# A change to a kernel

A Trainium2 kernel in raw Bass. Each change is traced through the code before it is run; then its result is given, and at the end why.

## The inputs

From the reference program:

~~~python
D_MODEL = 1024
BATCH = 1
SEQ = 256
DEPTH = 1
GRID_W = 64
CTX_LEN = 256
HEAD_DIM = 64
NA_HEADS = 8
NA_WIN_R = 8
NA_WIN_C = 16
GQA_HEADS = 8
GQA_KV_HEADS = 2
Q_BLOCK = 128
ROPE_THETA = 10000.0
N_EXPERTS = 32
TOP_K = 4
D_FF = D_MODEL
SWIGLU_LIMIT = 7.0
SWIGLU_ALPHA = 1.702
EXPERT_BLOCK = 128
NORM_EPS = 1e-6
NA_WIDTH = NA_HEADS * HEAD_DIM
GQA_WIDTH = GQA_HEADS * HEAD_DIM
GQA_KV_WIDTH = GQA_KV_HEADS * HEAD_DIM
IN_SPLITS = (NA_WIDTH, NA_WIDTH, GQA_KV_WIDTH, GQA_KV_WIDTH, NA_WIDTH, GQA_WIDTH, D_MODEL, D_MODEL)
KV_COLS = 2 * NA_WIDTH + 2 * GQA_KV_WIDTH
IN_COLS = sum(IN_SPLITS)
CHUNK = 64
GLA_HEADS = 4
GLA_DK = 64
GLA_DV = 128
GLA_LOWRANK = 16
GLA_TAU = 16.0
FOX_HEADS = 8
FOX_HD = 64
D_FF_2 = 2816
CONV_W = 3
EPS = 1e-6
GLA_WIDTH = GLA_HEADS * GLA_DV
FOX_WIDTH = FOX_HEADS * FOX_HD
IN_COLS_2 = sum(IN_SPLITS_2)
IN_OFFSETS = tuple(int(v) for v in np.cumsum(IN_SPLITS_2)[:-1])
_drawn_inputs = setup_inputs
def setup_inputs(seed=0):
    out = dict(first_inputs(seed))
    for name, value in second_inputs(seed + 1).items():
        if name != "x":
            out[name + "_2"] = value
    return out
def setup_inputs(seed=0):
    import zlib
    import numpy as np
    out = dict(_drawn_inputs(seed))
    spreads = {}
    factors = {'g_post_ffn': 2.977,
     'rpb': 3.609,
     'g_qnorm': 4.543,
     'g_knorm': 4.834,
     'b_router': 2.822,
     'b_gu': 6.633,
     'b_dn': 8.0,
     'norm_mix_g_2': 3.873,
     'gla_alpha_b_2': 3.783,
     'gla_out_norm_g_2': 8.0,
     'fox_q_norm_g_2': 8.0,
     'fox_k_norm_g_2': 8.0,
     'gate_b_2': 3.987,
     'norm_ffn_g_2': 12.512,
     'conv_b_2': 17.303,
     'norm_final_g_2': 7.811}
    for name, (base, spread) in spreads.items():
        noise = np.random.default_rng([zlib.crc32(name.encode()), seed]).standard_normal(out[name].shape)
        drawn = base * np.exp(spread * noise) if base else spread * noise
        out[name] = __import__('jax').numpy.asarray(drawn.astype(out[name].dtype))
    for name, factor in factors.items():
        out[name] = (out[name] * factor).astype(out[name].dtype)
    return out
~~~

## The kernel

This version passes the check below. Parts that the changes do not touch are left out, as marked.

~~~python
from contextlib import ExitStack
import concourse.bass as bass
import numpy as np
from concourse import mybir
F32 = mybir.dt.float32
I32 = mybir.dt.int32
ALU = mybir.AluOpType
ACT = mybir.ActivationFunctionType
AX = mybir.AxisListType
P = 128
D = 1024
KD = D // P
# ... lines 13 to 16 left out
DH = 64
# ... lines 18 to 27 left out
RING = 6
# ... lines 29 to 103 left out
HEAD1 = 2 + 2 + 2 + 2
FIRST_PAIRS = 2
# ... lines 106 to 112 stand in the diff
N_STREAM2 = 10 + 2 + 2 + 11 + 6
FIRST_MOD = [0, 1, 4, 5]
# ... lines 115 to 119 left out
FOX_STEPS = 8
PARTS = list(range(11)) + [12, 13, 11] + [14, 15, 16, 17, 19, 18] + [20, 23, 21, 22]
MEANS = [0, 1, 2, 3, 4, 6, 5, 7, 8, 9, 10, 11]
def two_blocks(nc, A, out):
    with ExitStack() as ctx:
# ... lines 125 to 142 left out
        PB = [ctx.enter_context(nc.psum_tensor(f"proj{i}", [P, 512], F32)) for i in range(4)]
# ... lines 144 to 146 left out
        def region(at, *dims, parts=P):
            n = int(np.prod(dims))
            assert at + n <= ARENA
            v = arena[0:parts, at:at + n]
            if len(dims) == 2:
                v = v.rearrange("p (a b) -> p a b", b=dims[1])
            elif len(dims) == 3:
                v = v.rearrange("p (a b c) -> p a b c", b=dims[1], c=dims[2])
            return v
# ... lines 156 to 196 left out
        mergedT = region(4096, KD, T)
        gain1 = region(10240, D)
# ... lines 199 to 206 left out
        scaled_mix = region(7168, TT, 512)
# ... lines 208 to 322 left out
        landed = [sem(f"slot_landed{i}") for i in range(RING)]
# ... lines 324 to 337 left out
        bank_done = sem("bank_done")
# ... lines 339 to 374 left out
        merged_ready = sem("merged_ready")
# ... lines 376 to 383 left out
        part_sq = sem("half_token_squares_ready")
# ... lines 385 to 398 left out
        y_weights = sem("pair_and_output_weight_sums_ready")
        y_tokens = sem("pair_and_output_token_sums_ready")
        y_added = sem("pair_and_output_product_added")
# ... lines 402 to 404 left out
        half_copied = sem("pair_product_copied")
# ... lines 406 to 479 left out
        N1 = len(stream1)
        used1 = [None] * 21
        for n, at in enumerate(FIRST_MOD):
            used1[at] = (mod_slots, n + 1)
        for at, used in zip(IN_SLOT, ((bank_done, 4), (bank_done, 6), (half_done, 7), (half_done, 14),
                                      (bank_done, HEAD1))):
            used1[at] = used
        for n, at in enumerate(GATE_SLOT):
            used1[at] = (gate_done, 4 * n + 4 if n < 2 else WHOLE_GATES + 7 * (n - 1))
        for n, at in enumerate(MOD_SLOT):
# ... lines 490 to 497 stand in the diff
        last1 = [max(n for n in range(N1) if n % RING == s) for s in range(RING)]
        stream2 = [A["stream2"][n] for n in range(N_STREAM2)]
# ... lines 500 to 512 left out
        def slot(n, *dims):
            v = ring[:, n % RING, 0:int(np.prod(dims))]
            return v.rearrange("p (k c) -> p k c", c=dims[1])
# ... lines 516 to 543 left out
        def pair_weight(g, k_half, h):
            return slot(PAIR_SLOTS[g][h], KD, 512)[:, 4 * k_half:4 * k_half + 4, :]
        def up_half(bank_):
            return bank_[:, 0:T].rearrange("p (c t) -> p c t", c=2)
        def up_block(n, k_half, j):
            W = slot(UP0 + n, KD, 512).rearrange("p k (c j f) -> p k c j f", c=2, j=2)
# ... lines 550 to 555 stand in the diff
        def early_weight(q, k_half, h):
            return slot(GATE_SLOT[2 + q], KD, 512)[:, 4 * k_half:4 * k_half + 4, 256 * h:256 * h + 256]
# ... lines 558 to 578 left out
        def half_of(h):
            return slice(512 * h, 512 * h + 512)
# ... lines 581 to 584 left out
        def _(sp):
            def load(n):
                if n >= RING:
                    sp.wait_ge(*used1[n - RING])
                size = int(np.prod(shape1[n])) // (2 if n == IN_SLOT[1] else 1)
                sp.dma_start(ring[:, n % RING, 0:size], stream1[n][:, 0:size]).then_inc(landed[n % RING], 16)
# ... lines 591 to 594 left out
            sp.dma_start(xtok[:], A["xtok"]).then_inc(x_in, 16)
            sp.dma_start(ctok, A["ctxtok"]).then_inc(ctx_in, 16)
# ... lines 597 to 600 left out
            def first_turn(s):
                if s:
                    sp.wait_ge(landed[s], landed_before[s])
                sp.dma_start(wheel(s), part_of(slice(0, 1), s)).then_inc(landed[s] if s else first_landed, 16)
            def second_turn(s):
                sp.wait_ge(landed[s], LANDED_FIRST)
                sp.dma_start(wheel(RING + s), part_of(slice(1, 2), s)).then_inc(landed[s], 16)
            first_turn(2)
            for s, part_ in ((1, 4), (2, 5)):
                sp.wait_ge(*used1[last1[s]])
                first_turn(part_)
            sp.wait_ge(pv_done, PAIRS)
# ... lines 613 to 623 stand in the diff
                sp.wait_ge(up_slot, RING + s - AHEAD + 1)
                second_turn(s)
            sp.wait_ge(route_dve, 5)
            n_items = sp.value_load(table[0:1, T_ITEMS:T_ITEMS + 1], min_val=NE, max_val=ITEMS - 1)
            n_turns = sp.value_load(table[0:1, T_TURNS:T_TURNS + 1], min_val=NE, max_val=NE + 1)
            def later_turn(g, place):
                e = sp.value_load(table[0:1, bass.ds(g + T_EXPERT, 1)], min_val=0, max_val=NE - 1)
                last = sp.snap(g * 16 + (LANDED_FIRST - 16))
                for s in range(RING):
# ... lines 633 to 636 left out
                    sp.wait_ge(up_slot, used)
                    sp.wait_ge(landed[s], last)
                    sp.dma_start(wheel(place_of(place, s)), part_of(bass.ds(e, 1), s)).then_inc(landed[s], 16)
# ... lines 640 to 647 left out
            for n in range(N2):
                if n < RING:
                    sp.wait_ge(up_slot, n_items * RING + (n + 1))
                else:
                    sp.wait_ge(*used2[n - RING])
                size = int(np.prod(shape2[n]))
                sp.dma_start(ring[:, n % RING, 0:size], stream2[n][:, 0:size]).then_inc(landed2[n % RING], 16)
            for tt in range(TT):
                for made, h in ((final_ready, LATE[tt]), (final_early, 1 - LATE[tt])):
                    sp.wait_ge(made, tt + 1)
# ... lines 658 to 669 left out
        def _(act):
            n_step = [0]
            def step(ins):
                n_step[0] += 1
                ins.then_inc(act_step, 1)
                act.wait_ge(act_step, n_step[0])
# ... lines 676 to 742 left out
            for tt in range(TT):
                act.wait_ge(heads_turned, tt + 1)
                nc.scalar.activation(qbT[:, tt], AS[tt][:, :].rearrange("p (a b) -> p a b", b=P), ACT.Copy,
                                     scale=DH ** -0.5).then_inc(heads_copied, 1)
# ... lines 747 to 777 left out
            for w in range(PAIRS):
# ... lines 779 to 787 left out
                if w < WHOLE_GATES:
                    act.wait_ge(gate_done, w + 1)
                    nc.scalar.activation(gates[:, w, :], PB[w % 2][:, 0:T], ACT.Tanh, scale=0.5).then_inc(gate_free, 1)
# ... lines 791 to 807 left out
            act.dma_start(gain1, mod_dram[0, :].partition_broadcast(P)).then_inc(gain1_in, 16)
# ... lines 809 to 811 left out
                act.dma_start(bgu[64 * n:64 * n + NE, :], A["b_gu"][:, n * D:n * D + D]).then_inc(bgu_in, 16)
# ... lines 813 to 825 stand in the diff
                act.wait_ge(mean_ready, MEANS.index(n) + 1)
                nc.scalar.activation(tok_r[:, n:n + 1], mean_ms[:, n:n + 1], ACT.Sqrt, bias=C("eps"))\
# ... lines 828 to 837 stand in the diff
            def copy_x_turned(c):
                act.wait_ge(x_turned, c + 1)
                nc.scalar.activation(hT[:, 4 * (c % 2):4 * (c % 2) + 4, tile_of(c // 2)],
# ... lines 841 to 848 stand in the diff
            copy_x_turned(0)
# ... lines 850 to 862 left out
            nc.scalar.activation(xg[:, 256:512], PB[0][:, 0:256], ACT.Copy).then_inc(xg_half, 1)
# ... lines 864 to 868 left out
            def expert_item(i, last=False):
# ... lines 870 to 873 left out
                nc.scalar.activation(esig, glu, ACT.Tanh, scale=0.5 * 1.702).then_inc(esig_ready, 1)
# ... lines 875 to 880 left out
                nc.scalar.activation(SelWT, PT[:, 0:T], ACT.Copy).then_inc(selwt_c, 1)
# ... lines 882 to 963 left out
            nc.scalar.activation(osq, og, ACT.Square).then_inc(gla_act, 1)
            pair_copy(1, 4, PB[0], fv[:, 1, :])
            act.wait_ge(gla_dve, 7)
            nc.scalar.activation(gla_ms, gla_ms, ACT.Sqrt, scale=1.0 / P, bias=C("eps")).then_inc(gla_act, 1)
# ... lines 968 to 970 left out
            def gate_tanh(g, h, dst, src):
                for c in range(2):
                    f = 4 * g + 2 * h + c
                    ins = nc.scalar.activation(dst[:, c, :], src[:, c, :], ACT.Tanh, scale=0.5,
                                               bias=half_gate_b[:, f:f + 1])
                return ins
            def gate_copies(g):
                first, _, third = gate_banks(g)
                for n, bank_, tt, h in ((1, first, 0, 0), (3, third, 1, 1), (4, first, 1, 0)):
# ... lines 980 to 988 stand in the diff
            def fox_tile_out(tt):
                act.wait_ge(pv_done, PAIRS + 4 * tt + 4)
                nc.scalar.activation(ofT[:, :, tt * P:tt * P + P], AO[:, :].rearrange("p (a b) -> p a b", b=P),
                                     ACT.Copy).then_inc(att_tile, 1)
            for w in range(FOX_STEPS):
                n = P * (w // 4 + 1)
                for j in range(2):
# ... lines 996 to 998 left out
                    nc.scalar.activation(Pm2[:, w % 2, j, 0:n], AS[j][:, 0:n], ACT.Exp,
# ... lines 1000 to 1006 stand in the diff
                if w == 7:
                    for tt in range(TT):
                        ev2(ogT[:, :, tt * P:tt * P + P], view=P)
# ... lines 1010 to 1016 left out
                nc.scalar.activation(PT2[:, w % 2, :, 0:n], PT[:, :].rearrange("p (a b) -> p a b", b=T)[:, :, 0:n],
                                     ACT.Copy).then_inc(fox_copied, 1)
# ... lines 1019 to 1028 left out
            def last_tap(s, j):
# ... lines 1030 to 1033 left out
                nc.scalar.activation(cv2[:, s % 2, j, :], up_raw[s % 2][:, 0, j, :], ACT.Identity,
                                     scale=col("conv_w", 2 * F2T + ft), bias=col("conv_b", ft)).then_inc(up_tap, 1)
            def gelu_parts(s):
                cv, ge = cv2[:, s % 2], ge2[:, s % 2]
                act.wait_ge(ffn_gate, 2 * s + 1)
                nc.scalar.activation(ge, cv, ACT.Square, scale=0.044715 ** 0.5).then_inc(ffn_act, 1)
# ... lines 1040 to 1061 left out
            def scale_early(tt):
# ... lines 1063 to 1065 left out
                nc.scalar.activation(final[:, tt, half_of(h)], final[:, tt, half_of(h)], ACT.Copy,
                                     scale=tok_r[:, 10 + tt:11 + tt]).then_inc(final_early, 1)
# ... lines 1068 to 1077 left out
        def _(dve):
            V = nc.vector
            n_step = [0]
            def step(ins):
                n_step[0] += 1
                ins.then_inc(dve_step, 1)
                dve.wait_ge(dve_step, n_step[0])
# ... lines 1085 to 1135 left out
            def mod_tile(m, j):
                n = MOD_SLOT[m]
                dve.wait_ge(landed[n % RING], 16 * (n // RING + 1))
                W = slot(n, 4, D)
# ... lines 1140 to 1310 left out
            def early_gate(w):
# ... lines 1312 to 1328 left out
                if w == 9:
                    V.tensor_tensor(tok_s3, h_block(0, 0), h_block(0, 1), ALU.subtract).then_inc(y_tokens, 1)
                    dve.wait_ge(y_tokens, 4 + 2)
                    V.tensor_tensor(tok_s4, h_block(1, 0), tok_s2, ALU.subtract).then_inc(y_tokens, 1)
# ... lines 1333 to 1354 left out
            def merge(B0, done, freed, freed0, ga, gb, dst, ready, between=None):
                for j in range(KD):
                    B = B0 + j
                    dve.wait_ge(done, B + 1)
# ... lines 1359 to 1361 left out
                    V.tensor_tensor(dst[:, j, :], ga(j), gb(j), ALU.add).then_inc(ready, 1)
                    if between is not None:
# ... lines 1364 to 1373 stand in the diff
            V.memset(POSI, 0.0)
            V.memset(WI, 0.0)
# ... lines 1376 to 1381 left out
            def token_mean(n):
                dve.wait_ge(part_sq, 1 + max(PARTS.index(2 * n), PARTS.index(2 * n + 1)))
# ... lines 1384 to 1421 left out
            def expert_one_hot(at):
                V.tensor_copy(OHb[0:NE, :], OH[:, at].to_broadcast([NE, CAP]))
# ... lines 1424 to 1440 stand in the diff
            top_logits(0)
            dve.wait_ge(x_turned, 4)
# ... lines 1443 to 1450 left out
            one_hot(0, slice(0, 1)).then_inc(sel_first, 1)
            dve.wait_ge(route_pe, 1)
            positions(1)
            one_hot(1, slice(0, 1)).then_inc(sel_ready, 1)
# ... lines 1455 to 1578 left out
            dve.wait_ge(part_sq, 11)
# ... lines 1580 to 1584 left out
            dve.wait_ge(part_sq, 14)
# ... lines 1586 to 1603 left out
            def pair_second_sum(g):
                dve.wait_ge(half_done, 14 + 7 * g + 1)
# ... lines 1606 to 1639 stand in the diff
            dve.wait_ge(gla_pe, 3)
            zf = Z[:, 512:528].rearrange("p (t h) -> p t h", h=NH)
# ... lines 1642 to 1675 left out
            for n in range(1, 3):
# ... lines 1677 to 1681 left out
                    step(ins)
# ... lines 1683 to 1689 stand in the diff
                f3 = fsq.rearrange("p t (h d) -> p (t h) d", d=DH)
# ... lines 1691 to 1735 left out
            def gate_sums_ahead(g):
# ... lines 1737 to 1739 left out
                V.tensor_tensor(gate_weight(g, 0, 1), gate_weight(g, 0, 1), gate_weight(g, 0, 0), ALU.subtract)\
# ... lines 1741 to 1747 stand in the diff
                dve.wait_ge(gate_done, GATES1 + 7 * g + 2)
# ... lines 1749 to 1755 stand in the diff
                first, _, third = gate_banks(g)
# ... lines 1757 to 1797 left out
            dve.wait_ge(gate_free, PAIRS + 2 * FOX_STEPS)
# ... lines 1799 to 1801 left out
            def output_weight_sums(j):
                k2 = slice(2 * (j % 2), 2 * (j % 2) + 2)
                if j < 2:
                    dve.wait_ge(landed2[12 % RING], land2(12))
                    dve.wait_ge(landed2[13 % RING], land2(13))
                    V.tensor_tensor(y_t[:, 0, k2], W22[:, k2], W12[:, k2], ALU.subtract).then_inc(y_weights, 1)
# ... lines 1808 to 1822 stand in the diff
                dve.wait_ge(bank_done2, Y0 + n)
                V.tensor_tensor(xtok[:, tt, half_of(h)], xtok[:, tt, half_of(h)], bank_[:, :], ALU.add)\
                 .then_inc(x_half if done else y_added, 1)
# ... lines 1826 to 1830 left out
            def normed_token(tt):
                token_mean(8 + tt)
                token_rstd(8 + tt)
                for h in range(2):
# ... lines 1835 to 1858 stand in the diff
                dve.wait_ge(actT_ready, j + 1)
# ... lines 1860 to 1862 left out
            def first_weight_sums(n):
                dve.wait_ge(landed2[(DN0 + n) % RING], land2(DN0 + n))
                W = down_pairs(n)
# ... lines 1866 to 1961 left out
            for n in range(6):
                W = down_pairs(n)
# ... lines 1964 to 1970 left out
            for n in range(6):
                W = down_pairs(n)
# ... lines 1973 to 1996 left out
        def _(pe):
# ... lines 1998 to 2025 left out
            def need(n):
                if state[0] is BANKS1:
                    pe.wait_ge(landed[n % RING], 16 * (n // RING + 1))
                else:
                    pe.wait_ge(landed2[n % RING], land2(n))
# ... lines 2031 to 2037 left out
            def tokens(W, src, tt, n=512, inside={}):
                pb = bank()
                for k in range(KD):
                    if k in inside:
                        inside[k]()
                    ins = mm(pb[:, 0:n], src[:, k, tt * P:tt * P + P], W[:, k, 0:n], start=k == 0, stop=k == KD - 1)
                ins.then_inc(state[1], 1)
            def mod_rows_of(half, slots_, pb):
                for m in slots_:
                    n = FIRST_MOD[2 * half + m]
                    need(n)
                    W = slot(n, 4, D)
# ... lines 2050 to 2293 left out
            halves = [(slice(CAP * b, CAP * b + CAP), slice(512 * b, 512 * b + 512)) for b in range(2)]
            def up_biases():
                for parts, feats in halves:
                    for n in range(2):
                        rows_ = slice(64 * n, 64 * n + 64)
# ... lines 2299 to 2313 stand in the diff
            turn_x(3)
            pe.wait_ge(ohb_ready, 1)
# ... lines 2316 to 2344 left out
            def down_biases():
                pe.wait_ge(route_dve, 5)
                for tt in range(TT):
                    for h in range(2):
                        mm(PB[2 * tt + h][:, :], wT[:, tile_of(tt)], bdn[:, half_of(h)], start=True, stop=False,
                           skip_group_check=True)
# ... lines 2351 to 2366 left out
            def combine(tt):
                for h in range(2):
                    rows_ = slice(CAP * h, CAP * h + CAP)
                    ins = mm(PB[2 * tt + h][:, :], SelWT[rows_, tile_of(tt)], yb[rows_, :], start=False, stop=False,
                             skip_group_check=True)
                return ins
            def expert_item(i, turn_, place, first=False):
                def weights(s, at):
# ... lines 2375 to 2490 left out
            tokens(slot(0, KD, 512), hT, 0, inside={4: lambda: pe.wait_ge(hT_ready, 2),
# ... lines 2492 to 2508 left out
            for b in range(2):
                features(slot(1, KD, 512), hT, 2 * b)
            def pair_product(g, n, bank_, tokens_, weights, start=True):
                for k in range(4):
                    ins = mm(bank_[:, :], tokens_[:, k, :], weights[:, k, :], start=start and k == 0, stop=k == 3,
                             skip_group_check=True)
                ins.then_inc(half_done, 1)
# ... lines 2516 to 2559 stand in the diff
            pair_3(0)
            pair_4(0)
# ... lines 2562 to 2586 left out
                if n:
                    ins.then_inc(gla_pe, 1)
# ... lines 2589 to 2595 stand in the diff
            for tt in range(TT):
                for s in range(tt + 1):
                    ins = mm(PB[3][:, T + tt * NH:T + (tt + 1) * NH], tri[:, s, tt * P:tt * P + P], logf[:, s, :],
                             start=s == 0, stop=s == tt, skip_group_check=True)
# ... lines 2600 to 2626 left out
            pair_6(1)
            pair_7(1)
# ... lines 2629 to 2637 stand in the diff
                    ins.then_inc(bank_done2, 1)
# ... lines 2639 to 2674 left out
            def gate_products_1(g):
                first, second, third = gate_banks(g)
                need(6 + g)
                if g < 2:
                    pe.wait_ge(act_evac2, 5 if g == 0 else 8)
                else:
# ... lines 2681 to 2711 stand in the diff
                        ins = nc.tensor.transpose(pb[:, c * P:c * P + P], og[:, tt, c * P:c * P + P], ident)
# ... lines 2713 to 2715 left out
            for w in range(FOX_STEPS):
                if w == FOX_STEPS - 1:
# ... lines 2718 to 2723 left out
                if w < FOX_STEPS - 1:
                    fox_scores(w + 1)
# ... lines 2726 to 2732 stand in the diff
                for k in range(4):
                    if last is not None and k == 3:
                        last()
                    ins = mm(bank_[:, :], tokens_[:, k, :], weights[:, k, :], start=start and k == 0, stop=k == 3,
                             skip_group_check=True)
                ins.then_inc(bank_done2, 1)
            need(12)
            need(13)
            pe.wait_ge(merged_ready2, 5)
# ... lines 2742 to 2759 stand in the diff
            def up_product(bank_, weights, tokens_, start=True):
                for c in range(2):
                    for k in range(4):
                        ins = mm(bank_[:, c * P:c * P + P], weights[:, k, c, :], tokens_[:, k, :], start=start and c + k == 0,
                                 stop=k == 3, skip_group_check=True)
# ... lines 2765 to 2806 left out
            def down_product(bank_, acts, weights, start=True, pair_ready=None):
                for j in range(F2T // 2):
                    if pair_ready is not None:
                        pair_ready(j)
                    ins = mm(bank_[:, :], acts[:, j, :], weights(j), start=start and j == 0, stop=j == F2T // 2 - 1,
                             skip_group_check=not start)
# ... lines 2813 to 2840 left out
def slots(w, cols):
# ... lines 2842 to 2844 left out
    for lo, hi in cols:
        flat = tiles[:, :, lo:hi].reshape(P, -1)
# ... lines 2847 to 2895 left out
    both = np.stack([get("c")[0], get("c_ctx")])
# ... lines 2897 to 2919 left out
~~~

## The check

Each version is built for the chip and then run in the instruction-level simulator with its race detector on. The run must end, and the outputs must be finite and agree with the reference within bounds. A version can fail by a data race, a semaphore race, a deadlock, NaN or inf, wrong values, a read of memory that it has not written, or a refusal by the build. The simulator fills memory that was never written with NaN and refuses most reads of bytes that still belong to an earlier tile.

## Change 1, to the kernel above

~~~diff
--- before.py
+++ after.py
@@ -106,7 +106,7 @@
 POST_AT = 11
 WHOLE_GATES = 8
 GATES1 = WHOLE_GATES + 7 * 2
-BANKS1 = ["none"] * 2 + ["act"] * (HEAD1 - 2) + ["dve"] * (8 + 4)
+BANKS1 = ["none"] * 2 + ["act"] * (HEAD1 - 2) + ["dve"] * 8
 BANKS2 = ["act"] * (4 + 4 + 2) + ["dve"] * 8
 PAIR_SLOTS = [(3, 4), (5, 2)]
 N_STREAM1 = 4 + 5 + 8 + 4 + 2 + 2
@@ -490,8 +490,8 @@
             used1[at] = (mod_used, n + 1)
         M1 = HEAD1
         used1 += [(bank_done, M1 + 8)] * 2
-        used1 += [(bank_done, M1 + 8 + 3), (bank_done, M1 + 8 + 4)]
-        assert len(used1) == N1 and M1 + 12 == len(BANKS1)
+        used1 += [(bank_done, M1 + 8 + 7), (bank_done, M1 + 8 + 5)]
+        assert len(used1) == N1 and M1 + 8 == len(BANKS1)
         landed_before = [16 * len([n for n in range(N1) if n % RING == s]) for s in range(RING)]
         LANDED_FIRST = landed_before[0]
         assert landed_before == [LANDED_FIRST] + [LANDED_FIRST - 16] * (RING - 1)
@@ -550,6 +550,15 @@
             return W[:, 4 * k_half:4 * k_half + 4, :, j, :]
         def h_block(k_half, tt):
             return hT[:, 4 * k_half:4 * k_half + 4, tt * P:tt * P + P]
+        mix_t = region(2048, 4, 512)
+        mix_s1, mix_s2, mix_s4 = (region(512 * i, 4, P) for i in range(3))
+        def mix_weight(k_half, h):
+            return slot(23 + h, KD, 512)[:, 4 * k_half:4 * k_half + 4, :]
+        def mix_block(k_half, tt):
+            return mergedT[:, 4 * k_half:4 * k_half + 4, tt * P:tt * P + P]
+        def four(flat):
+            return flat.rearrange("p (a t) -> p a t", t=P)
+        mix_out = [[region(1536, 4, P), mix_block(0, 0)], [region(2048, 4, P), mix_block(1, 0)]]
         tok_s1, tok_s2 = (region(18432 + 512 * i, 4, P) for i in range(2))
         tok_s3, tok_s4 = (region(10240 + 512 * i, 4, P) for i in range(2))
         early_t = region(8192, 4, T)
@@ -613,11 +622,13 @@
             first_turn(1)
             sp.wait_ge(bank_done, M1 + 8)
             first_turn(0)
-            for s, part_ in ((3, 0), (4, 1), (5, 2)):
+            for s, part_ in ((3, 0), (4, 1)):
                 sp.wait_ge(*used1[last1[s]])
                 second_turn(part_)
             sp.wait_ge(*used1[last1[0]])
             first_turn(3)
+            sp.wait_ge(*used1[last1[5]])
+            second_turn(2)
             sp.wait_ge(logits_done, TT)
             second_turn(AHEAD - 1)
             for s in range(AHEAD, RING):
@@ -813,13 +824,13 @@
             act.dma_start(bdn, A["b_dn"]).then_inc(bgu_in, 16)
             act.dma_start(arena[:, 12288:12800], A["small2"]).then_inc(small2_in, 16)
             n_part = [0]
-            def square_half(src):
+            def square_half(src, view=lambda flat: flat):
                 n = n_part[0]
                 n_part[0] += 1
                 if n >= 2:
                     act.wait_ge(part_sq, n - 1)
                 scratch = [spare, spare_in, spare_mid, spare_final][0 if n < 8 else 1 if n < 16 else n // 4 - 2][n % 2]
-                nc.scalar.activation(scratch, src, ACT.Square, scale=D ** -0.5,
+                nc.scalar.activation(view(scratch), src, ACT.Square, scale=D ** -0.5,
                                      accum_out=part_ms[:, PARTS[n]:PARTS[n] + 1])\
                   .then_inc(part_sq, 1)
             def token_root(n):
@@ -828,10 +839,13 @@
                   .then_inc(tok_root, 1)
             def load_table(func):
                 nc.scalar.activation(dummy, C("one"), func)
+            def mix_copy(n, bank_, tt, h):
+                act.wait_ge(bank_done, M1 + 8 + n)
+                nc.scalar.activation(mix_out[tt][h], four(bank_[:, :]), ACT.Copy).then_inc(half_copied, 1)
             def squares_of_y(tt):
-                for h in range(2):
-                    act.wait_ge(bank_done, M1 + 8 + 2 * tt + h + 1)
-                    square_half(PB[2 * tt + h][:, :])
+                for h, added in ((0, 1), (1, 2)) if tt == 0 else ((1, 3), (0, 4)):
+                    act.wait_ge(y_added, 18 + added)
+                    square_half(mix_out[tt][h], four)
             def square_of_x(c, nth=None):
                 act.wait_ge(x_half, (c if nth is None else nth) + 1)
                 square_half(xtok[:, c // 2 % TT, half_of(c % 2)])
@@ -841,8 +855,13 @@
                                      [PT, AO][c % 2][:, :].rearrange("p (a b) -> p a b", b=P), ACT.Copy)\
                   .then_inc(xT_ready, 1)
             load_table(ACT.Sqrt)
+            mix_copy(1, PB[0], 0, 0)
+            act.wait_ge(y_tokens, 8 + 3)
+            mix_copy(3, PB[1], 1, 1)
+            mix_copy(4, PB[0], 0, 1)
             squares_of_y(0)
             token_root(0)
+            mix_copy(6, PB[0], 1, 0)
             square_of_x(0)
             square_of_x(1)
             token_root(1)
@@ -980,9 +999,9 @@
                     act.wait_ge(gate_done, GATES1 + 7 * g + n)
                     nc.scalar.activation(gate_out(g, tt, h), up_half(bank_), ACT.Copy).then_inc(gate_free, 1)
             def gate_curves(g):
-                act.wait_ge(y_added, 30 + 3 * g + 1)
+                act.wait_ge(y_added, 34 + 3 * g + 1)
                 gate_tanh(g, 0, gate_out(g, 0, 0), gate_out(g, 0, 0))
-                act.wait_ge(y_added, 30 + 3 * g + 3)
+                act.wait_ge(y_added, 34 + 3 * g + 3)
                 gate_tanh(g, 1, gate_pair(g, 1), gate_pair(g, 1))
                 act.wait_ge(gate_done, GATES1 + 7 * g + 7)
                 gate_tanh(g, 0, gate_out(g, 1, 0), up_half(gate_banks(g)[0])).then_inc(gate_free, 1)
@@ -1000,7 +1019,7 @@
                                          bias=nmax[:, 2 * (w % 2) + j:2 * (w % 2) + j + 1],
                                          accum_out=den[:, w % 2, j:j + 1]).then_inc(exp_done, 1)
                 if w == 0:
-                    act.wait_ge(y_added, 18 + 10)
+                    act.wait_ge(y_added, 22 + 10)
                     nc.scalar.activation(esr, gr, ACT.Tanh, scale=0.5).then_inc(gla_act, 1)
                 if w == 5:
                     fox_tile_out(0)
@@ -1364,10 +1383,36 @@
                         between(j)
             dve.wait_ge(gate_free, PAIRS)
             sigmoid_gates(gates)
+            M11, M21, M12, M22 = mix_weight(0, 0), mix_weight(1, 0), mix_weight(0, 1), mix_weight(1, 1)
+            def mix_weight_sums(j):
+                k2 = slice(2 * (j % 2), 2 * (j % 2) + 2)
+                if j < 2:
+                    for n in (23, 24):
+                        dve.wait_ge(landed[n % RING], 16 * (n // RING + 1))
+                    V.tensor_tensor(mix_t[:, k2], M22[:, k2], M12[:, k2], ALU.subtract).then_inc(y_weights, 1)
+                elif j < 4:
+                    V.tensor_tensor(M12[:, k2], M12[:, k2], M11[:, k2], ALU.subtract).then_inc(y_weights, 1)
+            def mix_add(n, done, tt, h, bank_, other):
+                dve.wait_ge(bank_done, M1 + 8 + n)
+                dve.wait_ge(half_copied, 6 + done)
+                V.tensor_tensor(mix_out[tt][h], other, four(bank_[:, :]), ALU.add).then_inc(y_added, 1)
             merge(M1, bank_done, dve_evac, 0, lambda j: gates[:, j, :], lambda j: gates[:, KD + j, :],
-                  mergedT, merged_ready)
+                  mergedT, merged_ready, between=mix_weight_sums)
             dve.wait_ge(merged_ready, KD)
+            V.tensor_tensor(mix_s1, mix_block(0, 1), mix_block(1, 1), ALU.add).then_inc(y_tokens, 1)
+            dve.wait_ge(y_tokens, 8 + 1)
+            V.tensor_tensor(mix_s2, mix_s1, mix_block(0, 0), ALU.subtract).then_inc(y_tokens, 1)
             V.memset(bgu, 0.0).then_inc(bgu_zeroed, 1)
+            dve.wait_ge(bank_done, M1 + 8 + 1)
+            dve.wait_ge(y_weights, 16 + 2)
+            V.tensor_tensor(M11, mix_t, M11, ALU.add).then_inc(y_weights, 1)
+            V.tensor_tensor(mix_block(0, 1), mix_block(0, 0), mix_block(0, 1), ALU.subtract)
+            dve.wait_ge(y_tokens, 8 + 2)
+            V.tensor_tensor(mix_s4, mix_block(1, 0), mix_s2, ALU.subtract).then_inc(y_tokens, 1)
+            dve.wait_ge(bank_done, M1 + 8 + 2)
+            dve.wait_ge(y_weights, 16 + 5)
+            V.tensor_tensor(M21, M21, M11, ALU.subtract).then_inc(y_weights, 1)
+            mix_add(2, 1, 0, 0, PB[2], mix_out[0][0])
             OH_first = ident[0:NE, 0:NE]
             V.memset(OHb, 0.0)
             V.memset(logit, SENTINEL)
@@ -1424,17 +1469,28 @@
                 V.tensor_copy(OHb[64:64 + NE, :], OH[:, at].to_broadcast([NE, CAP])).then_inc(ohb_ready, 1)
             expert_one_hot(slice(0, 1))
             dve.wait_ge(gain1_in, 16)
+            def scale_mix(tt, h):
+                return V.tensor_tensor(four(scaled_mix[:, h, :]), mix_out[tt][h], four(gain1[:, half_of(h)]), ALU.mult)
             for tt in range(TT):
-                dve.wait_ge(part_sq, 4 * tt + 1)
-                V.tensor_tensor(scaled_mix[:, 0, :], PB[2 * tt][:, :], gain1[:, half_of(0)], ALU.mult)
+                if tt:
+                    mix_add(7, 4, 1, 0, PB[3], mix_out[1][0])
+                    dve.wait_ge(y_added, 18 + 4)
+                    scale_mix(1, 0)
+                    scale_mix(1, 1)
+                else:
+                    dve.wait_ge(y_added, 18 + 1)
+                    scale_mix(0, 0)
+                    mix_add(5, 3, 0, 1, PB[1], mix_out[0][1])
+                    dve.wait_ge(y_added, 18 + 2)
+                    scale_mix(0, 1)
                 token_mean(2 * tt)
-                step(V.tensor_tensor(scaled_mix[:, 1, :], PB[2 * tt + 1][:, :], gain1[:, half_of(1)], ALU.mult))
                 token_rstd(2 * tt)
                 for h in range(2):
                     V.scalar_tensor_tensor(out=xtok[:, tt, half_of(h)], in0=scaled_mix[:, h, :],
                                            scalar=tok_r[:, 2 * tt:2 * tt + 1], in1=xtok[:, tt, half_of(h)],
                                            op0=ALU.mult, op1=ALU.add).then_inc(x_half, 1)
                 if tt == 0:
+                    mix_add(6, 3, 1, 1, PB[0], mix_out[1][1])
                     dve.wait_ge(x_half, 2)
                     token_mean(1)
                     token_rstd(1)
@@ -1606,34 +1662,34 @@
                 V.tensor_tensor(pair_weight(g, 0, 0), y_t[:, g], pair_weight(g, 0, 0), ALU.add).then_inc(y_weights, 1)
             def pair_fourth_sum(g):
                 dve.wait_ge(half_done, 14 + 7 * g + 2)
-                dve.wait_ge(y_weights, 16 + 5 + 2 * g)
+                dve.wait_ge(y_weights, 22 + 5 + 2 * g)
                 V.tensor_tensor(pair_weight(g, 1, 0), pair_weight(g, 1, 0), pair_weight(g, 0, 0), ALU.subtract)\
                  .then_inc(y_weights, 1)
             def pair_first(g, W_):
-                dve.wait_ge(half_copied, 6 + 3 * g + 1)
+                dve.wait_ge(half_copied, 10 + 3 * g + 1)
                 dve.wait_ge(half_done, 14 + 7 * g + 2)
                 V.tensor_tensor(W_[:, 0, :], W_[:, 0, :], PB[1][:, :], ALU.add).then_inc(y_added, 1)
             def pair_third(g, W_, V_):
-                dve.wait_ge(half_copied, 6 + 3 * g + 3)
+                dve.wait_ge(half_copied, 10 + 3 * g + 3)
                 V.tensor_tensor(V_[:, 1, :], V_[:, 1, :], W_[:, 1, :], ALU.add).then_inc(y_added, 1)
             def pair_second(g, W_, V_):
                 dve.wait_ge(half_done, 14 + 7 * g + 5)
                 V.tensor_tensor(V_[:, 0, :], W_[:, 1, :], PB[2][:, :], ALU.add).then_inc(y_added, 1)
             def pair_fourth(g, W_, V_):
                 dve.wait_ge(half_done, 14 + 7 * g + 6)
-                dve.wait_ge(y_added, 18 + 6 * g + 2)
+                dve.wait_ge(y_added, 22 + 6 * g + 2)
                 V.tensor_tensor(V_[:, 1, :], V_[:, 1, :], PB[3][:, :], ALU.add).then_inc(y_added, 1)
                 V.tensor_tensor(W_[:, 1, :], W_[:, 1, :], PB[3][:, :], ALU.add).then_inc(y_added, 1)
             def pair_last(g, W_):
                 dve.wait_ge(half_done, 14 + 7 * g + 7)
-                dve.wait_ge(y_added, 18 + 6 * g + 5)
+                dve.wait_ge(y_added, 22 + 6 * g + 5)
                 V.tensor_tensor(W_[:, 1, :], W_[:, 1, :], PB[1][:, :], ALU.add).then_inc(y_added, 1)
             dve.wait_ge(hT_ready, 4)
             V.tensor_tensor(hs1, h_block(0, 1), h_block(1, 1), ALU.add).then_inc(y_tokens, 1)
             V.tensor_tensor(hs3, h_block(0, 0), h_block(0, 1), ALU.subtract)
-            dve.wait_ge(y_tokens, 8 + 1)
+            dve.wait_ge(y_tokens, 11 + 1)
             V.tensor_tensor(hs2, hs1, h_block(0, 0), ALU.subtract).then_inc(y_tokens, 1)
-            dve.wait_ge(y_tokens, 8 + 2)
+            dve.wait_ge(y_tokens, 11 + 2)
             V.tensor_tensor(hs4, h_block(1, 0), hs2, ALU.subtract).then_inc(y_tokens, 2)
             pair_sums_ahead(0)
             dve.wait_ge(gla_act, 3)
@@ -1683,7 +1739,7 @@
                 else:
                     ins.then_inc(gla_dve, 1)
             pair_last(0, fq)
-            dve.wait_ge(y_added, 18 + 6)
+            dve.wait_ge(y_added, 22 + 6)
             dve.wait_ge(gla_pe, 5)
             for src, at in ((fq, 0), (fk, 16)):
                 s3 = src.rearrange("p t (h d) -> p (t h) d", d=DH)
@@ -1741,7 +1797,7 @@
                  .then_inc(y_weights, 1)
             def gate_second_sum(g):
                 dve.wait_ge(gate_done, GATES1 + 7 * g + 1)
-                dve.wait_ge(y_weights, 24 + 4 * g + 1)
+                dve.wait_ge(y_weights, 30 + 4 * g + 1)
                 V.tensor_tensor(gate_weight(g, 0, 0), gate_t[g % 2], gate_weight(g, 0, 0), ALU.add).then_inc(y_weights, 1)
             def gate_first_quarter(g):
                 dve.wait_ge(gate_free, PAIRS + 4 * g + 1)
@@ -1749,7 +1805,7 @@
                 V.tensor_tensor(gate_out(g, 0, 0), gate_out(g, 0, 0), up_half(gate_banks(g)[1]), ALU.add)\
                  .then_inc(y_added, 1)
             def gate_fourth_sum(g):
-                dve.wait_ge(y_weights, 24 + 4 * g + 3)
+                dve.wait_ge(y_weights, 30 + 4 * g + 3)
                 V.tensor_tensor(gate_weight(g, 1, 0), gate_weight(g, 1, 0), gate_weight(g, 0, 0), ALU.subtract)\
                  .then_inc(y_weights, 1)
             def gate_middle_quarters(g):
@@ -1808,15 +1864,15 @@
                 elif j < 4:
                     V.tensor_tensor(W12[:, k2], W12[:, k2], W11[:, k2], ALU.subtract).then_inc(y_weights, 1)
                 elif j < 6:
-                    dve.wait_ge(y_weights, 40 + j - 1)
+                    dve.wait_ge(y_weights, 46 + j - 1)
                     V.tensor_tensor(y_t[:, 1, k2], y_t[:, 0, k2], W11[:, k2], ALU.add).then_inc(y_weights, 1)
             merge(M2, bank_done2, dve_evac2, 0, lambda j: gate2_tile[j], lambda j: gate2_tile[KD + j], merged2,
                   merged_ready2, between=output_weight_sums)
             dve.wait_ge(merged_ready2, KD)
             V.tensor_tensor(y_s1, y_tokens_of(0, 1), y_tokens_of(1, 1), ALU.add).then_inc(y_tokens, 1)
-            dve.wait_ge(y_tokens, 12 + 1)
+            dve.wait_ge(y_tokens, 15 + 1)
             V.tensor_tensor(y_s2, y_s1, y_tokens_of(0, 0), ALU.subtract).then_inc(y_tokens, 1)
-            dve.wait_ge(y_tokens, 12 + 2)
+            dve.wait_ge(y_tokens, 15 + 2)
             V.tensor_tensor(y_s4, y_tokens_of(1, 0), y_s2, ALU.subtract).then_inc(y_tokens, 1)
             V.tensor_tensor(y_tokens_of(0, 1), y_tokens_of(0, 0), y_tokens_of(0, 1), ALU.subtract).then_inc(y_tokens, 1)
             def add_output(n, bank_, tt, h, done=False):
@@ -1835,24 +1891,24 @@
                     norm_half(hn2, tt, h, 8 + tt, gain_ffn)
             add_output(1, y_banks[0], 0, 0)
             early_up_sums(0)
-            dve.wait_ge(y_added, 42 + 1)
+            dve.wait_ge(y_added, 46 + 1)
             add_output(2, y_banks[1], 0, 0, done=True)
-            dve.wait_ge(y_weights, 40 + 6)
+            dve.wait_ge(y_weights, 46 + 6)
             V.tensor_tensor(W21, W21, y_t[:, 1], ALU.subtract).then_inc(y_weights, 1)
             add_output(3, y_banks[2], 1, 1)
             add_output(4, y_banks[0], 0, 1)
-            dve.wait_ge(y_added, 42 + 2)
+            dve.wait_ge(y_added, 46 + 2)
             add_output(4, y_banks[0], 1, 1)
             add_output(4, y_banks[0], 1, 0)
-            dve.wait_ge(y_added, 42 + 3)
+            dve.wait_ge(y_added, 46 + 3)
             add_output(5, y_banks[2], 0, 1, done=True)
             dve.wait_ge(gain_ffn_in, 16)
             normed_token(0)
-            dve.wait_ge(y_added, 42 + 5)
+            dve.wait_ge(y_added, 46 + 5)
             add_output(6, y_banks[3], 1, 1, done=True)
             early_up_sums(1)
             add_output(6, y_banks[3], 1, 0)
-            dve.wait_ge(y_added, 42 + 6)
+            dve.wait_ge(y_added, 46 + 6)
             add_output(7, y_banks[2], 1, 0, done=True)
             normed_token(1)
             def pair_sums(j):
@@ -2299,15 +2355,34 @@
                         ins = mm(AS[n][parts, :], OHb[rows_, :], bgu[rows_, feats], start=True, stop=False,
                                  skip_group_check=True)
                 ins.then_inc(bias_added, 1)
+            def mix_product(bank_, tokens_, weights, start=True):
+                for k in range(4):
+                    ins = mm(bank_[:, :], tokens_[:, k, :], weights[:, k, :], start=start and k == 0, stop=k == 3,
+                             skip_group_check=True)
+                ins.then_inc(bank_done, 1)
+            need(23)
+            need(24)
+            pe.wait_ge(merged_ready, 5)
+            mix_product(PB[0], mix_block(0, 0), mix_weight(0, 0))
             pe.wait_ge(merged_ready, KD)
-            need(23)
-            tokens(slot(23, KD, 512), mergedT, 0)
-            need(24)
-            tokens(slot(24, KD, 512), mergedT, 0)
-            tokens(slot(23, KD, 512), mergedT, 1)
+            mix_product(PB[2], mix_block(1, 0), mix_weight(1, 0))
+            pe.wait_ge(y_tokens, 8 + 1)
+            pe.wait_ge(y_weights, 16 + 4)
+            mix_product(PB[1], mix_s1, mix_weight(0, 1))
+            pe.wait_ge(y_tokens, 8 + 2)
+            pe.wait_ge(y_weights, 16 + 5)
+            pe.wait_ge(half_copied, 6 + 1)
+            mix_product(PB[0], mix_s2, mix_weight(0, 0), start=False)
+            pe.wait_ge(y_tokens, 8 + 3)
+            pe.wait_ge(half_copied, 6 + 2)
+            mix_product(PB[1], mix_s4, mix_weight(1, 1), start=False)
+            pe.wait_ge(half_copied, 6 + 3)
+            mix_product(PB[0], mix_block(0, 1), mix_t, start=False)
+            pe.wait_ge(y_weights, 16 + 6)
+            mix_product(PB[3], mix_block(1, 1), mix_weight(1, 0))
             turn_x(0)
             turn_x(1)
-            tokens(slot(24, KD, 512), mergedT, 1)
+            pe.wait_ge(y_added, 18 + 4)
             router(0)
             idle_turns(AS[0], 5)
             turn_x(2)
@@ -2516,44 +2591,44 @@
             def pair_1(g):
                 need(PAIR_SLOTS[g][0])
                 if g:
-                    pe.wait_ge(half_copied, 6 + 3)
+                    pe.wait_ge(half_copied, 10 + 3)
                 else:
                     pe.wait_ge(act_evac2, 1)
                 pair_product(g, 1, PB[0], h_block(0, 0), pair_weight(g, 0, 0))
             def pair_2(g):
                 if g:
-                    pe.wait_ge(y_added, 18 + 6)
+                    pe.wait_ge(y_added, 22 + 6)
                 else:
                     pe.wait_ge(act_evac2, 2)
                 pair_product(g, 2, PB[1], h_block(1, 0), pair_weight(g, 1, 0))
             def pair_3(g):
                 if g:
-                    pe.wait_ge(y_added, 18 + 3)
+                    pe.wait_ge(y_added, 22 + 3)
                 else:
                     pe.wait_ge(act_evac2, 3)
-                pe.wait_ge(y_tokens, 8 + 1)
-                pe.wait_ge(y_weights, 16 + 2 + 2 * g)
+                pe.wait_ge(y_tokens, 11 + 1)
+                pe.wait_ge(y_weights, 22 + 2 + 2 * g)
                 pair_product(g, 3, PB[2], hs1, pair_weight(g, 0, 1))
             def pair_4(g):
-                pe.wait_ge(y_tokens, 8 + 2)
-                pe.wait_ge(half_copied, 6 + 3 * g + 1)
-                pe.wait_ge(y_weights, 16 + 5 + 2 * g)
+                pe.wait_ge(y_tokens, 11 + 2)
+                pe.wait_ge(half_copied, 10 + 3 * g + 1)
+                pe.wait_ge(y_weights, 22 + 5 + 2 * g)
                 pair_product(g, 4, PB[0], hs2, pair_weight(g, 0, 0), start=False)
             def pair_5(g):
                 need(PAIR_SLOTS[g][1])
-                pe.wait_ge(y_tokens, 8 + 4)
-                pe.wait_ge(half_copied, 6 + 3 * g + 2)
+                pe.wait_ge(y_tokens, 11 + 4)
+                pe.wait_ge(half_copied, 10 + 3 * g + 2)
                 pair_product(g, 5, PB[2], hs4, pair_weight(g, 1, 1), start=False)
             def pair_6(g):
                 if g:
-                    pe.wait_ge(y_added, 18 + 5)
+                    pe.wait_ge(y_added, 22 + 5)
                     pe.wait_ge(gla_act, 9)
                 else:
                     pe.wait_ge(act_evac2, 4)
                 pair_product(g, 6, PB[3], hs3, y_t[:, g])
             def pair_7(g):
-                pe.wait_ge(y_weights, 16 + 6 + 2 * g)
-                pe.wait_ge(y_added, 18 + 6 * g + 1)
+                pe.wait_ge(y_weights, 22 + 6 + 2 * g)
+                pe.wait_ge(y_added, 22 + 6 * g + 1)
                 pair_product(g, 7, PB[1], h_block(1, 1), pair_weight(g, 1, 0))
             pair_1(0)
             pair_2(0)
@@ -2589,7 +2664,7 @@
             pair_7(0)
             logf = Z[:, 512:528].rearrange("p (t h) -> p t h", h=NH)
             pe.wait_ge(gla_dve, 2)
-            pe.wait_ge(y_added, 18 + 5)
+            pe.wait_ge(y_added, 22 + 5)
             for s in range(TT):
                 for row0 in (0, 64):
                     mm(PB[3][row0:row0 + NH, 0:T], logf[:, s, :], tri[:, s, :], start=s == 0, stop=s == 1)
@@ -2629,9 +2704,9 @@
             pe.wait_ge(qb_ready, 2)
             for tt in range(TT):
                 for src in (fq, fk):
-                    pe.wait_ge(half_copied, 6 + 6)
+                    pe.wait_ge(half_copied, 10 + 6)
                     if B[0] > 4:
-                        pe.wait_ge(y_added, 18 + 12)
+                        pe.wait_ge(y_added, 22 + 12)
                     pb = bank()
                     for c in range(4):
                         ins = nc.tensor.transpose(pb[:, c * P:c * P + P], src[:, tt, c * P:c * P + P], ident)
@@ -2681,31 +2756,31 @@
                     pe.wait_ge(gate_free, PAIRS + 4 * (g - 1))
                 gate_product(first, h_block(0, 0), gate_weight(g, 0, 0))
                 if g:
-                    pe.wait_ge(y_added, 30 + 3 * g - 2)
+                    pe.wait_ge(y_added, 34 + 3 * g - 2)
                 else:
                     pe.wait_ge(act_evac2, 6)
                 gate_product(second, h_block(1, 0), gate_weight(g, 1, 0))
                 if g:
-                    pe.wait_ge(y_added, 30 + 3 * g)
+                    pe.wait_ge(y_added, 34 + 3 * g)
                 else:
                     pe.wait_ge(act_evac2, 7)
-                pe.wait_ge(y_weights, 24 + 4 * g + 2)
+                pe.wait_ge(y_weights, 30 + 4 * g + 2)
                 gate_product(third, hs1, gate_weight(g, 0, 1))
                 pe.wait_ge(gate_free, PAIRS + 4 * g + 1)
-                pe.wait_ge(y_weights, 24 + 4 * g + 3)
+                pe.wait_ge(y_weights, 30 + 4 * g + 3)
                 gate_product(first, hs2, gate_weight(g, 0, 0), start=False)
             def gate_products_2(g):
                 first, _, third = gate_banks(g)
                 pe.wait_ge(gate_free, PAIRS + 4 * g + 3)
                 gate_product(first, hs3, gate_t[g % 2], start=False)
                 gate_product(third, hs4, gate_weight(g, 1, 1), start=False)
-                pe.wait_ge(y_weights, 24 + 4 * g + 4)
-                pe.wait_ge(y_added, 30 + 3 * g + 2)
+                pe.wait_ge(y_weights, 30 + 4 * g + 4)
+                pe.wait_ge(y_added, 34 + 3 * g + 2)
                 gate_product(first, h_block(1, 1), gate_weight(g, 1, 0), start=False)
             def turn_gated():
                 pe.wait_ge(gla_dve, 9)
                 pe.wait_ge(gate_free, PAIRS + 4 * (FOX_STEPS // 2 - 1))
-                pe.wait_ge(y_added, 30 + 3 * (FOX_STEPS // 2) - 2)
+                pe.wait_ge(y_added, 34 + 3 * (FOX_STEPS // 2) - 2)
                 for tt in range(TT):
                     pb = bank()
                     for c in range(4):
@@ -2726,7 +2801,7 @@
                 if w:
                     fox_values(w - 1)
             fox_values(FOX_STEPS - 1)
-            pe.wait_ge(y_added, 30 + 3 * (FOX_STEPS // 2))
+            pe.wait_ge(y_added, 34 + 3 * (FOX_STEPS // 2))
             pe.wait_ge(gate_free, PAIRS + 2 * FOX_STEPS)
             branches(10, 11, ogT, ofT, att_tile, 4 + 2)
             def output_product(bank_, tokens_, weights, start=True, last=None):
@@ -2742,18 +2817,18 @@
             output_product(y_banks[0], y_tokens_of(0, 0), y_weight(0, 0))
             pe.wait_ge(merged_ready2, KD)
             output_product(y_banks[1], y_tokens_of(1, 0), y_weight(1, 0))
-            pe.wait_ge(y_weights, 40 + 6)
-            pe.wait_ge(y_tokens, 12 + 1)
+            pe.wait_ge(y_weights, 46 + 6)
+            pe.wait_ge(y_tokens, 15 + 1)
             output_product(y_banks[2], y_s1, y_weight(0, 1))
-            pe.wait_ge(y_tokens, 12 + 2)
-            pe.wait_ge(y_added, 42 + 1)
+            pe.wait_ge(y_tokens, 15 + 2)
+            pe.wait_ge(y_added, 46 + 1)
             output_product(y_banks[0], y_s2, y_t[:, 1], start=False)
-            pe.wait_ge(y_tokens, 12 + 3)
-            pe.wait_ge(y_added, 42 + 2)
+            pe.wait_ge(y_tokens, 15 + 3)
+            pe.wait_ge(y_added, 46 + 2)
             output_product(y_banks[2], y_s4, y_weight(1, 1), start=False)
-            pe.wait_ge(y_tokens, 12 + 4)
+            pe.wait_ge(y_tokens, 15 + 4)
             output_product(y_banks[3], y_tokens_of(0, 1), y_t[:, 0])
-            pe.wait_ge(y_weights, 40 + 7)
+            pe.wait_ge(y_weights, 46 + 7)
             pe.wait_ge(x_half, 10)
             output_product(y_banks[2], y_tokens_of(1, 1), y_weight(1, 0),
                            last=lambda: [turn_normed(hn2, c, 4) for c in (0, 1)])
~~~

### Trace

**Step 1. Hunks in order.**
- `BANKS1` loses four "dve" entries. `used1` for slots 23 and 24 becomes `bank_done` M1+8+7 and M1+8+5, with M1 = 8.
- New names: `mix_t` (arena 2048..4096), `mix_s1`, `mix_s2`, `mix_s4` (0..1536), `mix_out` (1536..2048, `mix_block(0,0)`, 2048..2560, `mix_block(1,0)`).
- sp: `first_turn(3)` now precedes `second_turn(2)`.
- act: `square_half` gains a view, `mix_copy` is new, and `squares_of_y` waits on `y_added`.
- dve: `mix_weight_sums`, the token sums, `mix_add` and `scale_mix` are new. One `step` is removed.
- pe: four `tokens` calls become seven `mix_product` calls on PB[0..3].
- Later waits shift: `half_copied` +4, `y_added` +4, `y_weights` +6, `y_tokens` +3.

**Step 2. Algebra.** Call the token blocks A11, A12 (tt 0) and A21, A22 (tt 1).
- `mix_t` = M22−M12. M12 becomes M12−M11. M11 becomes `mix_t`+M11 = M22−(M12−M11). M21 becomes M21−T2.
- s1 = A21+A22, s2 = s1−A11, s4 = A12−s2, and `mix_block(0,1)` becomes A11−A21.
- PB[0] holds P1, then U2 = P1+s2·T2, then U3 = U2+S3·T3. PB[1] holds s1·T1, then adds s4·M22. PB[2] = A12·B21. PB[3] = A22·(B21−T2).
- Outputs: C11 = copy 1 + PB[2]; C12 = copy 4 + PB[1]; C22 = copy 3 + PB[0] at U3; C21 = copy 6 + PB[3]. All four match the seven-product form, signs included.

**Step 3. Counts.**
- `half_copied`: four copies give 7, 8, 9, 10. The later base 6 becomes 10.
- `y_added`: adds 2, 5, 6, 7 give 19..22; 18 becomes 22, 30 becomes 34, 42 becomes 46.
- `y_weights`: `between` gives 17..20, M11 gives 21, M21 gives 22. The bases 16, 24, 40 become 22, 30, 46.
- `y_tokens`: s1, s2, s4 give 9, 10, 11; 8 becomes 11 and 12 becomes 15.

Each of these four is raised by one engine only in the printed lines, so no foreign increment meets a wait.

**Step 4. Do the products start on free banks without `bank()`?** `merge` takes bank B0+j. With four banks in rotation, j = 4 lies in PB[0]; the rotation itself is in left-out lines. `pe.wait_ge(merged_ready, 5)` follows the j = 4 read, and `merged_ready, KD` covers the other banks. Product 1 reads merged j = 0..3 only. On accumulation, `start=False` on PB[0] and PB[1] follows a `start=True` product over all 512 columns of that bank, with no other start between. By the Trainium skill's PSUM page the bits stay set and the later products add.

**Step 5. Weight slots.** Product 4 reads new M11 after `y_weights` 21, and product 7 reads new M21 after 22. M11 is overwritten after `bank_done, M1+8+1`, M21 after `+2`. The last reads are product 7 for slot 23 and product 5 for slot 24, matching `used1`. On sp, `last1[0]` = 24 waits 5 and `last1[5]` = 23 waits 7, and the new order follows that. The two turns use different `landed` semaphores. Loads 23 and 24 wait on `used1[17]` and `used1[18]`, set partly in left-out lines.

**Step 6. Overwrites in SBUF.**
- Copy 3 writes `mix_block(1,0)`. Its readers are product 2 (`bank_done` +3 is waited) and s4 (`y_tokens, 8 + 3`).
- Copy 4 writes `mix_block(0,0)`, read by product 1, s2 and the S3 subtraction. The last is issued before s4 on the strict FIFO dve, and act has waited on s4.
- Copy 6 writes 2048..2560 inside `mix_t`, last read by product 6, which `+6` covers.
- Who else owns arena 0..4096, or where `wheel(0)` and `spare` lie, is left out.

**Step 7. Removed `step`.** `scaled_mix` is read by `scalar_tensor_tensor` after `token_mean` and `token_rstd`. In the old code `token_rstd` directly preceded the use of `tok_r` as a scalar, so its own completion must be awaited inside its left-out body. If so, the scale issued before it is complete as well. Each add result is read only after `y_added` 19, 20 or 22.

**Step 8. Can the waits form a cycle?** Products 1 and 2 need only merged data. s1 and s2 need no bank. Product 3 needs `y_weights` 20. Product 4 needs copy 1, copy 3 needs s4, product 5 needs copy 3, product 6 needs copy 4. Add 5 needs `half_copied` 9, then act squares C12 and goes on to copy 6. Add 7 needs `half_copied` 10, and pe waits `y_added, 18 + 4` only before `router(0)`. No cycle appears.

**Step 9. Which engines touch each PSUM bank?**
- PB[0] write 4 waits `half_copied` 7, write 6 waits 9.
- PB[1] write 5 waits 8. Add 5 reads PB[1] with `half_copied` ≥ 9, after copy 3.
- PB[2] and PB[3] are read by dve alone.
- PB[0] after product 6 has two readers: act `mix_copy(6, PB[0], 1, 0)` and dve `mix_add(6, 3, 1, 1, PB[0], mix_out[1][1])`. Both wait `bank_done, M1 + 8 + 6`.

Is the second pair ordered? The add waits `half_copied, 6 + 3`, which is copy 4. Copy 6 is the tenth increment. Just before the add, dve has followed `token_rstd(0)`, answered by `token_root(0)`, which act issues before `mix_copy(6)`. Act waits on nothing from add 6 before copy 6. So no printed line orders the two in either direction.

**Step 10. Does read against read matter?** The skill's PSUM page says ScalarE-read with VectorE-read on one bank and quadrant raises `PSUM_COLLISION` and mostly returns wrong data. Both accesses cover all four quadrants of PB[0]. The old code read these banks from both engines too, but held dve with `dve.wait_ge(part_sq, 4 * tt + 1)`, and with `token_mean(2 * tt)` for the second half, so each dve read came after act's square. The new pair has no such line. Timing may separate them: dve has a reciprocal and two 512-wide operations first. If product 6 is the late event, both engines are released by the same increment and overlap directly.

**Step 11. After the pair.** `router(0)` waits `y_added` 22. That covers add 6, and through add 7's wait for `half_copied` 10 it also covers copy 6. Later writes to PB[0] are safe.

**Step 12. Weighing.** Values, counts and SBUF reuse hold on the printed lines. The one open place is PB[0] after product 6, read by act and dve with no order between them. A checker that treats only writes as conflicts would let it through, and placement in the left-out arena lines stays uncertain. The forecast is a PSUM bank conflict between `mix_copy(6)` and `mix_add(6)`, held with moderate confidence.

Verdict before the run: it fails with a data race (chance of passing: 44 in 100).

### Result

The version failed with a data race.

~~~text
PsumBankConflict: PSUM bank conflict (core 0): DVE READ(proj0) and the earlier Activation READ(proj0) both use PSUM bank 0, partitions 0-31, and nothing orders them: the earlier instruction is Activation instruction #152 and engine DVE is only synchronized with Activation instructions through #151.
Prior Instruction I-1573 : ACT Activation wait:S[bank_done]>=22 out=[dt.float32@arena_ring_set+2048:[[50176, 128], [1, 512]]] in=[dt.float32@proj0_set:[[512, 128], [1, 512]], 0, 1, 0] func=ActivationFunctionType.Copy  update:S[pair_product_copied]++1
Current Instruction I-2740 : DVE TensorTensor wait:S[pair_product_copied]>=9 out=[dt.float32@arena_ring_set+5120:[[50176, 128], [256, 4], [1, 128]]] in=[dt.float32@arena_ring_set+5120:[[50176, 128], [256, 4], [1, 128]], dt.float32@proj0_set:[[512, 128], [1, 512]]] op=AluOpType.add  update:S[pair_and_output_product_added]++1
~~~

## Trying a fix

Step 9 found this fault. The message's Activation #152 is `mix_copy(6, PB[0], 1, 0)`, waiting `bank_done` 22; the DVE read is add 6, waiting `half_copied` 9. Add 6 must count the tenth copy, so its `done` becomes 4.

~~~diff
--- before.py
+++ after.py
@@ -1491,5 +1491,5 @@
                                            op0=ALU.mult, op1=ALU.add).then_inc(x_half, 1)
                 if tt == 0:
-                    mix_add(6, 3, 1, 1, PB[0], mix_out[1][1])
+                    mix_add(6, 4, 1, 1, PB[0], mix_out[1][1])
                     dve.wait_ge(x_half, 2)
                     token_mean(1)
~~~

Add 6 now waits `half_copied` 10, which copy 6 raises on completion, so the two reads of PB[0] are ordered. Copy 6 needs product 6, adds 2 and 5, and `token_root(0)`, whose mean precedes add 6 on dve; none needs add 6, so no cycle appears. No count changes. The remaining risk is a later fault hidden by this one, such as arena placement or `wheel` reuse in left-out lines. Chance of passing: 83 in 100.

The patched version passed the check.

The pass bears out the cause: making add 6 wait for `half_copied` 10 orders its read of PB[0] after copy 6, in the simulator; the patched version was not run on a chip. This cures the fault and keeps all seven products, giving up only the freedom for add 6 to run beside or before copy 6. Another place would be act: `act.wait_ge(y_added, 18 + 3)` before copy 6, the opposite order.

## Why change 1 failed

The rule, from the message and the Trainium skill's PSUM page alike: two engines may not use one bank × 32-partition quadrant unordered, even when both only read. Before the change `dve.wait_ge(part_sq, 4 * tt + 1)` and `token_mean(2 * tt)` held each dve read behind act's square of the same bank.

A chip is at risk too: if the two reads overlap, that page's collision error can follow, and mostly wrong data as well, near the edge of the overlap even without the error (this kernel: not run).

The trace in hindsight. The forecast was right. Step 9 decided it: both readers wait `bank_done, M1 + 8 + 6`, and `half_copied, 6 + 3` stops at copy 4. One sentence of step 7 is false: not every add result is read only after `y_added` 19, 20 or 22, since act's `squares_of_y(1)` reads add 6's result after 18+3 = 21. That wait still covers add 6, so the slip does no harm. Step 8's "Products 1 and 2 need only merged data" is also too narrow: `need(23)` and `need(24)` stand before product 1, so both products wait for the two weight slots as well. The version with the fix ran to its end, so no cycle came of that. The counts of step 3 hold when recounted: `y_added` 19..22, `half_copied` 7..10, `y_weights` 17..22, `y_tokens` 9..11. Step 10's "dve has a reciprocal" is a guess about the left-out body of `token_rstd`. Steps 4, 5, 6 and 7 also lean on left-out lines: the bank rotation, part of `used1`, arena owners, `token_rstd`. The result settles step 12's doubt whether reads count as conflicts. The patched version differs from the failing one in add 6's wait alone, so its pass, in the simulator, also speaks for steps 2 to 6 and 8, and for the removed `step` of step 7.

To carry over. When a change lets two engines use the same bank and quadrant of PSUM, even only to read, check that a wait makes one access follow the completion of the other. Either order will do, but two waits on the same product's increment order neither.
